# A change to a kernel

A Trainium2 kernel in Tile. Each change is traced through the code before it is run; then its result is given, and at the end why.

## The inputs

From the reference program:

~~~python
D_MODEL = 1024
BATCH = 1
SEQ = 256
DEPTH = 2
N_A_LAYERS = (DEPTH + 1) // 2
N_B_LAYERS = DEPTH - N_A_LAYERS
HEAD_DIM = 64
MEM_HEADS = 4
MEM_WIDTH = MEM_HEADS * HEAD_DIM
PRIMARY_WIDTH = D_MODEL - MEM_WIDTH
B_HEADS = PRIMARY_WIDTH // HEAD_DIM
CONV_CH = PRIMARY_WIDTH
CONV_WIDTH = 31
D_FF = 256 * ((8 * D_MODEL // 3 + 255) // 256)
MOBA_BLOCK = 256
MOBA_TOPK = 3
Q_CHUNK = 16
ROPE_THETA = 500000.0
ROPE_DIM = HEAD_DIM // 4
EPS = 1e-6
kernel_name = 'conformer_conv_moba_yoco_hybrid'
_drawn_inputs = setup_inputs
def setup_inputs(seed: int = 0) -> dict:
    key = jax.random.key(seed)
    it = iter(jax.random.split(key, 64))
    def w(shape, fan_in):
        return jax.random.normal(next(it), shape, jnp.float32) * fan_in ** -0.5
    def gain(shape):
        return 1.0 + 0.01 * jax.random.normal(next(it), shape, jnp.float32)
    def bias(shape):
        return 0.01 * jax.random.normal(next(it), shape, jnp.float32)
    x = jax.random.normal(next(it), (BATCH, SEQ, D_MODEL), jnp.float32)
    mem = jax.random.normal(next(it), (BATCH, 256, D_MODEL), jnp.float32)
    offsets = jax.random.randint(next(it), (BATCH, 1), 0, 8192, dtype=jnp.int32)
    positions = (offsets + jnp.arange(SEQ, dtype=jnp.int32)[None, :]).astype(jnp.int32)
    return {
        'x': x, 'mem': mem, 'positions': positions,
        'ffn1_norm_g': gain((DEPTH, D_MODEL)),
        'ffn1_w_gate': w((DEPTH, D_MODEL, D_FF), D_MODEL),
        'ffn1_w_up': w((DEPTH, D_MODEL, D_FF), D_MODEL),
        'ffn1_w_down': w((DEPTH, D_FF, D_MODEL), D_FF),
        'mix_norm_g': gain((DEPTH, D_MODEL)),
        'mem_norm_g': gain((DEPTH, D_MODEL)),
        'w_mem_kv': w((DEPTH, D_MODEL, 2 * MEM_WIDTH), D_MODEL),
        'mem_q_norm_g': gain((DEPTH, HEAD_DIM)),
        'mem_k_norm_g': gain((DEPTH, HEAD_DIM)),
        'w_o': w((DEPTH, PRIMARY_WIDTH + MEM_WIDTH, D_MODEL), PRIMARY_WIDTH + MEM_WIDTH),
        'ffn2_norm_g': gain((DEPTH, D_MODEL)),
        'ffn2_w_gate': w((DEPTH, D_MODEL, D_FF), D_MODEL),
        'ffn2_w_up': w((DEPTH, D_MODEL, D_FF), D_MODEL),
        'ffn2_w_down': w((DEPTH, D_FF, D_MODEL), D_FF),
        'a_w_in': w((N_A_LAYERS, D_MODEL, 2 * CONV_CH + MEM_WIDTH), D_MODEL),
        'a_dw_kernel': w((N_A_LAYERS, CONV_WIDTH, 1, CONV_CH), CONV_WIDTH),
        'a_dw_bias': bias((N_A_LAYERS, CONV_CH)),
        'a_ln_g': gain((N_A_LAYERS, CONV_CH)),
        'a_ln_b': bias((N_A_LAYERS, CONV_CH)),
        'kv_norm_g': gain((D_MODEL,)),
        'w_kv': w((D_MODEL, 2 * PRIMARY_WIDTH), D_MODEL),
        'k_norm_g': gain((HEAD_DIM,)),
        'b_w_in': w((N_B_LAYERS, D_MODEL, PRIMARY_WIDTH + MEM_WIDTH), D_MODEL),
        'b_q_norm_g': gain((N_B_LAYERS, HEAD_DIM)),
    }
def setup_inputs(seed=0):
    import zlib
    import numpy as np
    out = dict(_drawn_inputs(seed))
    spreads = {}
    factors = {'ffn1_norm_g': 8.0,
     'mix_norm_g': 8.0,
     'mem_norm_g': 8.0,
     'mem_q_norm_g': 8.0,
     'mem_k_norm_g': 8.0,
     'ffn2_norm_g': 8.0,
     'a_dw_bias': 35.936,
     'a_ln_g': 64.0,
     'a_ln_b': 64.0,
     'kv_norm_g': 34.272,
     'k_norm_g': 35.813,
     'b_q_norm_g': 38.359}
    for name, (base, spread) in spreads.items():
        noise = np.random.default_rng([zlib.crc32(name.encode()), seed]).standard_normal(out[name].shape)
        drawn = base * np.exp(spread * noise) if base else spread * noise
        out[name] = __import__('jax').numpy.asarray(drawn.astype(out[name].dtype))
    for name, factor in factors.items():
        out[name] = (out[name] * factor).astype(out[name].dtype)
    return out
~~~

## The kernel

This version passes the check below.

~~~python
from contextlib import ExitStack
import numpy as np
import concourse.bass as bass
import concourse.tile as tile
from concourse import mybir
from concourse._compat import with_exitstack
F32 = mybir.dt.float32
F32R = mybir.dt.float32r
BF16 = mybir.dt.bfloat16
I32 = mybir.dt.int32
AF = mybir.ActivationFunctionType
ALU = mybir.AluOpType
AX = mybir.AxisListType
P = 128
DM = 1024
KD = DM // P
SEQ = 256
NT = SEQ // P
DFF = 2816
KF = DFF // P
HD = 64
MEM_HEADS = 4
MW = MEM_HEADS * HD
PW = DM - MW
BH = PW // HD
NPAIR = BH // 2
CC = PW // P
TAPS = 31
PAD = TAPS - 1
ROT = 16
HALF = ROT // 2
EPS = 1e-6
SCALE = HD ** -0.5
CH = 2048
HC = 1024
NEG = -1e30
SPLIT_CHUNKS = 2
DVE_TAPS = (12, 31, 0, 31, 16, 4)
POOL_TAPS = (19, 0, 31, 0, 15, 0)
PE_TAPS = TAPS - DVE_TAPS[-1] - POOL_TAPS[-1]
MEM_AT = 9
LO_POOL = 4
Q_AT = 6
INV_FREQ = [float.fromhex(h) for h in (
    "0x1.0000000000000p+0", "0x1.8d27600000000p-3", "0x1.3411900000000p-5", "0x1.ddee9e0000000p-8",
    "0x1.72ba420000000p-10", "0x1.1f91f00000000p-12", "0x1.be21880000000p-15", "0x1.5a0f4e0000000p-17")]
TWO_PI = 6.283185307179586
PI_1 = 6.28125
PI_2 = 0.0019340515136718750
PI_3 = TWO_PI - PI_1 - PI_2
ROUND = 12582912.0
V_FFN1, V_MIX, V_MEM, V_FFN2, V_KV = 0, 16, 32, 48, 64
V_TAP = 72
V_CB = V_TAP + CC * TAPS
V_LG = V_CB + CC
V_LB = V_LG + CC
NV = V_LB + CC
TAP_PE = V_TAP + CC * TAPS - PE_TAPS
G_MQ, G_MK, G_K, G_Q = 0, 2, 4, 5
NG = 6
C_ID, C_MASK, C_FREQ = 0, P, 2 * P
NCONST = 2 * P + HALF
@with_exitstack
def tile_kernel(ctx: ExitStack, tc: tile.TileContext, w, xT, memT, pos, vec, hg, const, out):
    nc = tc.nc
    cp = ctx.enter_context(tc.tile_pool(name="cp", bufs=1))
    wp = ctx.enter_context(tc.tile_pool(name="wp", bufs=3))
    yp = ctx.enter_context(tc.tile_pool(name="yp", bufs=2))
    tp = ctx.enter_context(tc.tile_pool(name="tp", bufs=2))
    ps = ctx.enter_context(tc.tile_pool(name="ps", bufs=2, space=bass.MemoryType.PSUM))
    cst = cp.tile([P, NCONST], F32, name="cst")
    vt = cp.tile([P, NV], F32, name="vt")
    gt = cp.tile([P, NG * HD], F32, name="gt")
    pt = cp.tile([P, NT], I32, name="pt")
    x = cp.tile([P, KD, SEQ], F32, name="x")
    mT = cp.tile([P, KD, SEQ], F32, name="mT", tag="t8k")
    ident = cst[:, C_ID:C_ID + P]
    onec = cp.tile([P, 1], F32, name="onec")
    nc.vector.memset(onec, 1.0 / DM)
    warm = cp.tile([P, 1], F32, name="warm")
    nc.scalar.activation(warm, onec, AF.Silu)
    nc.scalar.dma_start(vt[:, :V_TAP], vec[:, :V_TAP])
    raw0 = wp.tile([P, CH], F32, name="raw0", tag="raw", bufs=3)
    nc.sync.dma_start(x[:, :2], xT[:, :2])
    nc.sync.dma_start(raw0[:, :HC // 2], w[0][:, :HC // 2])
    nc.sync.dma_start(x[:, 2:4], xT[:, 2:4])
    nc.sync.dma_start(raw0[:, HC // 2:HC], w[0][:, HC // 2:HC])
    nc.sync.dma_start(x[:, 4:6], xT[:, 4:6])
    nc.sync.dma_start(x[:, 6:], xT[:, 6:])
    nc.sync.dma_start(raw0[:, HC:], w[0][:, HC:])
    onel = cp.tile([P, 1], F32, name="onel")
    nc.vector.memset(onel, 1.0 / PW)
    onem = cp.tile([P, P], F32, name="onem")
    nc.vector.memset(onem, 1.0 / PW)
    mhalf = cp.tile([P, 16], F32, name="mhalf")
    nc.vector.memset(mhalf, -0.5)
    state = {"chunk": 0, "half": 0, "raw": None, "order": False, "last": None}
    def behind(i, other):
        tc.add_manual_dep(i.ins, other.ins.name,
                          mybir.DependencyInfo(mybir.DependencyClass.NoSync, mybir.DependencyReason.DATA),
                          reason="issue order")
    def in_order(i):
        if state["order"] and state["last"] is not None:
            behind(i, state["last"])
        state["last"] = i
    def tables(func):
        behind(nc.scalar.activation(warm, onec, func), state["func"])
    def mmul(*a, **k):
        i = nc.tensor.matmul(*a, **k)
        in_order(i)
        return i
    def transp(*a, **k):
        in_order(nc.tensor.transpose(*a, **k))
    def load_chunk(n):
        if n == 0:
            return raw0
        raw = wp.tile([P, CH], F32, name=f"raw{n}", tag="raw", bufs=3)
        if n < 3:
            nc.sync.dma_start(raw[:, :HC], w[n][:, :HC])
            state["sync"] = nc.sync.dma_start(raw[:, HC:], w[n][:, HC:])
        else:
            state["sync"] = nc.sync.dma_start(raw, w[n])
        return raw
    def raw_chunk():
        assert state["half"] == 0
        state["chunk"] += 1
        return load_chunk(state["chunk"] - 1)
    def half_chunk(lo_after=None):
        n, h = state["chunk"], state["half"]
        if h == 0:
            state["raw"] = load_chunk(n)
        raw = state["raw"][:, h * HC:(h + 1) * HC]
        wh = wp.tile([P, HC], F32R, name=f"wh{n}_{h}", tag="wh", bufs=4)
        wl = wp.tile([P, HC], F32R, name=f"wl{n}_{h}", tag="wl", bufs=4)
        q = HC // 2 if n == 0 and h == 0 else HC
        for c in range(0, HC, q):
            s = slice(c, c + q)
            state["act"] = nc.scalar.activation(wh[:, s], raw[:, s], AF.Copy)
            if lo_after is None:
                state["dve"] = nc.vector.tensor_tensor(wl[:, s], raw[:, s], wh[:, s].bitcast(F32), op=ALU.subtract)
        if lo_after is None:
            pass
        else:
            behind(nc.gpsimd.tensor_tensor(wl, raw, wh.bitcast(F32), op=ALU.subtract), lo_after)
        state["chunk"], state["half"] = (n, 1) if h == 0 else (n + 1, 0)
        return wh, wl
    def tiles_of(n_half, n_lo=0, lo_after=None):
        for n in range(n_half):
            wh, wl = half_chunk(lo_after if n < n_lo else None)
            for i in range(8):
                yield wh[:, i * P:(i + 1) * P], wl[:, i * P:(i + 1) * P]
    def mm3(o, wt, yh, yl, k, first, last):
        h, l = wt
        mmul(o, h, yh[:, k], start=first, stop=False)
        mmul(o, h, yl[:, k], start=False, stop=False)
        mmul(o, l, yh[:, k], start=False, stop=last)
    def mm_group(o, y):
        for k, wt in enumerate(tiles_of(1)):
            mm3(o[:, :SEQ], wt, y[0], y[1], k, k == 0, k == KD - 1)
    def mm3_tok(o, wh, wl, yh, yl, t, k, n, first, last):
        s = slice(t * P, (t + 1) * P)
        c = slice(k % 4 * n, (k % 4 + 1) * n)
        mmul(o, yh[:, k, s], wh[:, c], start=first, stop=False)
        mmul(o, yh[:, k, s], wl[:, c], start=False, stop=False)
        mmul(o, yl[:, k, s], wh[:, c], start=False, stop=last)
    def psum(name, tag="mm", bufs=4):
        return ps.tile([P, 512], F32, name=name, tag=tag, bufs=bufs)
    def y_tiles(name):
        return (yp.tile([P, KD, SEQ], F32R, name=name + "h", tag="yh"),
                yp.tile([P, KD, SEQ], F32R, name=name + "l", tag="yl"))
    def y_both(name):
        return y_tiles(name) + (yp.tile([P, KD, SEQ], F32, name=name + "w", tag="yl"),)
    def scaled_split(y, src, k, g, on_dve=False):
        if len(y) == 3:
            yh, yl, yw = y
            nc.scalar.activation(yw[:, k], src, AF.Copy, scale=vt[:, g + k:g + k + 1])
            nc.scalar.activation(yh[:, k], yw[:, k], AF.Copy)
            nc.vector.tensor_tensor(yl[:, k], yw[:, k], yh[:, k].bitcast(F32), op=ALU.subtract)
            return
        yh, yl = y
        if on_dve:
            nc.vector.tensor_scalar(yh[:, k], src, vt[:, g + k:g + k + 1], None, op0=ALU.mult)
        else:
            nc.scalar.activation(yh[:, k], src, AF.Copy, scale=vt[:, g + k:g + k + 1])
        nc.vector.scalar_tensor_tensor(yl[:, k], src, vt[:, g + k:g + k + 1], yh[:, k].bitcast(F32),
                                       op0=ALU.mult, op1=ALU.subtract)
    def square_sum(name, acc, src, first):
        if first:
            nc.scalar.activation(acc, src, AF.Square)
        else:
            sq = tp.tile([P, SEQ], F32, name=name, tag="sq")
            nc.scalar.activation(sq, src, AF.Square)
            nc.gpsimd.tensor_tensor(acc, acc, sq, op=ALU.add)
    def rstd_cols(name, acc):
        pr = psum(name + "p", "aux", 2)
        for i in range(NT):
            mmul(pr[:, i:i + 1], acc[:, i * P:(i + 1) * P], onec, start=True, stop=True)
        v = tp.tile([P, NT], F32, name=name + "v", tag="rv")
        nc.vector.tensor_scalar(v, pr[:, :NT], EPS, None, op0=ALU.add)
        state["stat"] = state["last"]
        r = tp.tile([P, NT], F32, name=name, tag="rc", bufs=3)
        nc.gpsimd.tensor_tensor(r, v, mhalf[:, :NT], op=ALU.pow)
        return r
    def bcast_rows(name, r):
        pb = psum(name + "p", "aux", 2)
        for i in range(NT):
            transp(pb[:, i * P:(i + 1) * P], r[:, i:i + 1].to_broadcast([P, P]), ident)
        state["rows"] = state["last"]
        rb = tp.tile([P, SEQ], F32, name=name, tag="rb")
        nc.vector.tensor_copy(rb, pb[:, :SEQ])
        return rb
    def norm_stats(name, acc):
        r = rstd_cols(name + "r", acc)
        return r, bcast_rows(name + "b", r)
    def new_acc(name):
        return tp.tile([P, SEQ], F32, name=name, tag="acc")
    def ffn(name, y, acc, nexts, store=False, both=False, hook=None, after=None):
        yh, yl = y
        hh = cp.tile([P, KF, SEQ], F32R, name=name + "hh", tag="hh")
        hl = cp.tile([P, KF, SEQ], F32R, name=name + "hl", tag="hl")
        rb, first = None, acc is None
        for j in range(KF):
            if hook and j > 1:
                with tc.issue_after(state["act"].ins), tc.issue_after(state["dve"].ins), \
                        tc.issue_after(state["sync"].ins):
                    hook(j)
            pg, pu = psum(f"{name}g{j}"), psum(f"{name}u{j}")
            for o in (pg, pu):
                if first and j == 1:
                    with tc.issue_after(state["stat" if o is pg else "rows"].ins):
                        mm_group(o, y)
                else:
                    mm_group(o, y)
                if acc is None:
                    acc = new_acc(name + "acc0")
                    with tc.issue_after(state["act"].ins):
                        nc.scalar.dma_start(cst, const)
                        for k in range(KD):
                            square_sum(f"{name}q0{k}", acc, x[:, k], k == 0)
            if rb is None:
                _, rb = norm_stats(name + "n", acc)
            g = tp.tile([P, SEQ], F32, name=f"{name}gs{j}", tag="g")
            nc.vector.tensor_tensor(g, pg[:, :SEQ], rb, op=ALU.mult)
            s = tp.tile([P, SEQ], F32, name=f"{name}s{j}", tag="s")
            state["func"] = nc.scalar.activation(s, g, AF.Silu)
            h = tp.tile([P, SEQ], F32, name=f"{name}h{j}", tag="h")
            nc.vector.tensor_tensor(h, pu[:, :SEQ], s, op=ALU.mult)
            nc.scalar.activation(hh[:, j], h, AF.Copy)
            nc.vector.tensor_tensor(hl[:, j], h, hh[:, j].bitcast(F32), op=ALU.subtract)
        if after:
            tables(after)
        ys = [(y_both if both else y_tiles)(f"{name}y{i}") for i in range(len(nexts))]
        acc = new_acc(name + "acc")
        it = tiles_of(KD * KF // 8)
        for m in range(KD):
            po = psum(f"{name}o{m}")
            for k in range(KF):
                mm3(po[:, :SEQ], next(it), hh, hl, k, k == 0, k == KF - 1)
            d = tp.tile([P, SEQ], F32, name=f"{name}d{m}", tag="g")
            nc.vector.scalar_tensor_tensor(d, po[:, :SEQ], 0.5, rb, op0=ALU.mult, op1=ALU.mult)
            nc.vector.tensor_tensor(x[:, m], d, x[:, m], op=ALU.add)
            if store:
                nc.sync.dma_start(out[m], x[:, m])
                continue
            for yy, g in zip(ys, nexts):
                scaled_split(yy, x[:, m], m, g)
            square_sum(f"{name}q{m}", acc, x[:, m], m == 0)
        return ys, acc
    def heads_norm(name, t, n):
        sq = tp.tile([P, MW], F32, name=name + "q", tag="sq")
        nc.scalar.activation(sq[:, :n * HD], t, AF.Square)
        ms = tp.tile([P, 4], F32, name=name + "m", tag="ms")
        nc.vector.tensor_reduce(ms[:, :n], sq[:, :n * HD].rearrange("p (h d) -> p h d", d=HD), axis=AX.X, op=ALU.add)
        return ms
    def rope(name, q3, t):
        n = q3.shape[1]
        a = tp.tile([P, 4, ROT], F32, name=name + "a", tag="ra")
        b = tp.tile([P, 4, ROT], F32, name=name + "b", tag="rbb")
        nc.vector.tensor_tensor(a[:, :n], q3[:, :, :ROT], cosT[:, t, None, :].to_broadcast([P, n, ROT]), op=ALU.mult)
        nc.vector.tensor_tensor(b[:, :n, :HALF], q3[:, :, HALF:ROT],
                                sinT[:, t, None, :HALF].to_broadcast([P, n, HALF]), op=ALU.mult)
        nc.vector.tensor_tensor(b[:, :n, HALF:], q3[:, :, :HALF],
                                sinT[:, t, None, HALF:].to_broadcast([P, n, HALF]), op=ALU.mult)
        nc.vector.tensor_tensor(q3[:, :, :ROT], a[:, :n], b[:, :n], op=ALU.add)
    def gain_b(g, n):
        return gt[:, None, g * HD:(g + 1) * HD].to_broadcast([P, n, HD])
    def to_heads_T(name, src, dst, pair0, t):
        pp = psum(name, "aux", 2)
        for i in range(2):
            transp(pp[:, i * P:(i + 1) * P], src[:, i * P:(i + 1) * P], ident)
        nc.scalar.activation(dst[:, pair0:pair0 + 2, t * P:(t + 1) * P],
                             pp[:, :2 * P].rearrange("p (a b) -> p a b", a=2), AF.Copy)
    def proj_tok(name, y, use):
        os_ = [psum(f"{name}{t}") for t in range(NT)]
        if len(y) == 3:
            raw = raw_chunk()
            for k in range(KD):
                for t in range(NT):
                    mmul(os_[t][:, :MW], y[2][:, k, t * P:(t + 1) * P], raw[:, k * MW:(k + 1) * MW],
                                     start=k == 0, stop=k == KD - 1)
            for t in range(NT):
                use(t, os_[t][:, :MW])
            return
        yh, yl = y[:2]
        for k in range(KD):
            if k % 4 == 0:
                wh, wl = half_chunk()
            for t in range(NT):
                mm3_tok(os_[t][:, :MW], wh, wl, yh, yl, t, k, MW, k == 0, k == KD - 1)
        for t in range(NT):
            use(t, os_[t][:, :MW])
    def keys(name, y, r, g, dst, pair0, rot):
        def use(t, o):
            tt = tp.tile([P, MW], F32, name=f"{name}t{t}", tag="tok")
            nc.scalar.activation(tt, o, AF.Copy, scale=r[:, t:t + 1])
            ms = heads_norm(f"{name}s{t}", tt, 4)
            v = tp.tile([P, 4], F32, name=f"{name}v{t}", tag="hv")
            nc.vector.tensor_scalar(v, ms, 1.0 / HD, EPS, op0=ALU.mult, op1=ALU.add)
            rk = tp.tile([P, 4], F32, name=f"{name}r{t}", tag="hr")
            nc.gpsimd.tensor_tensor(rk, v, mhalf[:, :4], op=ALU.pow)
            t3 = tt.rearrange("p (h d) -> p h d", d=HD)
            nc.vector.tensor_tensor(t3, t3, rk[:, :, None].to_broadcast([P, 4, HD]), op=ALU.mult)
            nc.gpsimd.tensor_tensor(t3, t3, gain_b(g, 4), op=ALU.mult)
            if rot:
                rope(f"{name}o{t}", t3, t)
            to_heads_T(f"{name}p{t}", tt, dst, pair0, t)
        proj_tok(name + "k", y, use)
    def values(name, y, r, dst, col0):
        def use(t, o):
            nc.scalar.activation(dst[:, t, col0:col0 + MW], o, AF.Copy, scale=r[:, t:t + 1])
        proj_tok(name + "v", y, use)
    def queries(name, y, r, g, dst, pair0, cdst, head0, rot, defer=None):
        def use(t, o):
            ms = heads_norm(f"{name}s{t}", o, 4)
            qg = tp.tile([P, MW], F32, name=f"{name}t{t}", tag="tok")
            q3 = qg.rearrange("p (h d) -> p h d", d=HD)
            nc.vector.tensor_tensor(q3, o.rearrange("p (h d) -> p h d", d=HD), gain_b(g, 4), op=ALU.mult)
            r2 = tp.tile([P, 1], F32, name=f"{name}r2{t}", tag="r2")
            nc.vector.tensor_scalar(r2, r[:, t:t + 1], r[:, t:t + 1], 1.0 / HD, op0=ALU.mult, op1=ALU.mult)
            v = tp.tile([P, 4], F32, name=f"{name}v{t}", tag="hv")
            nc.vector.tensor_scalar(v, ms, r2, EPS, op0=ALU.mult, op1=ALU.add)
            rq = tp.tile([P, 4], F32, name=f"{name}r{t}", tag="hr")
            nc.gpsimd.tensor_tensor(rq, v, mhalf[:, :4], op=ALU.pow)
            nc.vector.tensor_scalar(cdst[:, head0:head0 + 4, t], rq, r[:, t:t + 1], SCALE, op0=ALU.mult, op1=ALU.mult)
            if rot:
                rope(f"{name}o{t}", q3, t)
            def turn():
                to_heads_T(f"{name}p{t}", qg, dst, pair0, t)
            if defer is None:
                turn()
            else:
                defer.append(turn)
        proj_tok(name + "q", y, use)
    def attend_pair(name, qT, cq, head0, kT, v, vcol0, pair, cat, kc, causal):
        po = {}
        def steps(e):
            hs = slice(e * HD, (e + 1) * HD)
            h = head0 + e
            S = psum(f"{name}s{e}", "sc", 2)
            if causal:
                spans = ((0, P), (P, 3 * P))
                width = 3 * P
            else:
                spans = ((0, SEQ), (SEQ, 2 * SEQ))
                width = 2 * SEQ
            for t, (lo, hi) in enumerate(spans):
                mmul(S[:, lo:hi], qT[hs, pair, t * P:(t + 1) * P], kT[hs, pair, :hi - lo],
                     start=True, stop=not causal)
                if causal:
                    mmul(S[:, hi - P:hi], identb, maskb, start=False, stop=True)
            mx = tp.tile([P, NT], F32, name=f"{name}m{e}", tag="mx")
            if causal:
                for t, (lo, hi) in enumerate(spans):
                    nc.vector.tensor_reduce(mx[:, t:t + 1], S[:, lo:hi], axis=AX.X, op=ALU.max)
            else:
                nc.vector.tensor_reduce(mx, S.rearrange("p (t k) -> p t k", t=NT), axis=AX.X, op=ALU.max)
            nb = tp.tile([P, NT], F32, name=f"{name}n{e}", tag="nb")
            nc.vector.scalar_tensor_tensor(nb, mx, -1.0, cq[:, h, :], op0=ALU.mult, op1=ALU.mult)
            pr = tp.tile([P, 512], F32, name=f"{name}p{e}", tag="pr")
            sm = tp.tile([P, NT], F32, name=f"{name}u{e}", tag="sm")
            for t, (lo, hi) in enumerate(spans):
                state["func"] = nc.scalar.activation(pr[:, lo:hi], S[:, lo:hi], AF.Exp, bias=nb[:, t:t + 1],
                                     scale=cq[:, h, t:t + 1], accum_out=sm[:, t:t + 1])
            rs = tp.tile([P, NT], F32, name=f"{name}rs{e}", tag="rs")
            nc.vector.reciprocal(rs, sm)
            for t, (lo, hi) in enumerate(spans):
                nc.vector.tensor_scalar(pr[:, lo:hi], pr[:, lo:hi], rs[:, t:t + 1], None, op0=ALU.mult)
            yield
            pp = psum(f"{name}pp{e}", "aux", 2)
            if causal:
                blocks = ((0, 0), (P, P), (2 * P, 2 * P))
            else:
                blocks = ((0, 0), (P, 2 * P), (2 * P, P), (3 * P, 3 * P))
            for src, dst in blocks:
                transp(pp[:, dst:dst + P], pr[:, src:src + P], ident)
            pT = tp.tile([P, 512], F32, name=f"{name}t{e}", tag="pT")
            if e:
                nc.vector.tensor_copy(pT[:, :width], pp[:, :width])
            else:
                nc.scalar.activation(pT[:, :width], pp[:, :width], AF.Copy)
            yield
            if e == 0:
                po[0] = psum(name + "o")
            o = po[0]
            vc = slice(vcol0 + e * HD, vcol0 + (e + 1) * HD)
            mmul(o[hs, :SEQ], v[:, 0, vc], pT[:, :SEQ], start=True, stop=False)
            if causal:
                mmul(o[hs, P:SEQ], v[:, 1, vc], pT[:, SEQ:SEQ + P], start=False, stop=True)
            else:
                mmul(o[hs, :SEQ], v[:, 1, vc], pT[:, SEQ:], start=False, stop=True)
            if e == 1:
                ch, cl = cat
                nc.scalar.activation(ch[:, kc], o[:, :SEQ], AF.Copy)
                nc.vector.tensor_tensor(cl[:, kc], o[:, :SEQ], ch[:, kc].bitcast(F32), op=ALU.subtract)
            yield
        return steps(0), steps(1)
    def run(pair):
        for st in pair:
            for _ in st:
                pass
    def mem_prep(layer):
        y = y_tiles(f"my{layer}")
        for k in range(KD):
            scaled_split(y, mT[:, k], k, V_MEM + layer * KD)
        return y
    def mem_kv(layer, y, rm):
        kT = cp.tile([P, 2, SEQ], F32, name=f"mk{layer}", tag="mk")
        v = cp.tile([P, NT, MW], F32, name=f"mv{layer}", tag="mv")
        keys(f"mk{layer}", y, rm, G_MK + layer, kT, 0, False)
        values(f"mv{layer}", y, rm, v, 0)
        return kT, v
    def out_proj(name, cat, g, *lo):
        pos = [psum(f"{name}o{i}") for i in range(KD // 2)]
        o = [pos[m // 2][:, m % 2 * SEQ:(m % 2 + 1) * SEQ] for m in range(KD)]
        it = tiles_of(KD, *lo)
        first = {}
        def mm(m, k, last):
            (h, l), (yh, yl) = next(it), cat
            i = mmul(o[m], h, yh[:, k], start=m % 2 == 0 and k == CC, stop=False, skip_group_check=True)
            if k == CC:
                first[m] = i
                if m % 2:
                    behind(i, first[m - 1])
            mmul(o[m], h, yl[:, k], start=False, stop=False, skip_group_check=True)
            mmul(o[m], l, yh[:, k], start=False, stop=last, skip_group_check=True)
        for m in range(KD):
            for k in range(CC, KD):
                mm(m, k, False)
        yield
        ys = y_tiles(name + "y")
        acc = new_acc(name + "acc")
        for m in range(KD):
            for k in range(CC):
                mm(m, k, k == CC - 1)
            nc.vector.tensor_tensor(x[:, m], o[m], x[:, m], op=ALU.add)
            scaled_split(ys, x[:, m], m, g)
            square_sum(f"{name}q{m}", acc, x[:, m], m == 0)
        yield ys, acc
    y = y_tiles("y0")
    for k in range(KD):
        scaled_split(y, x[:, k], k, V_FFN1, k % 2 == 1)
    kv0 = []
    def prepare(j):
        if j == MEM_AT:
            my = mem_prep(0)
            kv0.extend(mem_kv(0, my, rm))
        if j >= 10:
            for i in range((j - 10) * 4, min((j - 9) * 4, PE_TAPS)):
                nc.scalar.activation(diag[:, i], ident, AF.Copy, scale=vt[:, TAP_PE + i:TAP_PE + i + 1])
        if j != 5:
            return
        nc.sync.dma_start(vt[:, V_TAP:], vec[:, V_TAP:])
        nc.sync.dma_start(pt, pos)
        nc.sync.dma_start(gt, hg)
        nc.sync.dma_start(mT, memT)
        nc.vector.tensor_copy(identb, ident)
        nc.vector.tensor_copy(maskb, cst[:, C_MASK:C_MASK + P])
        posf = cp.tile([P, NT], F32, name="posf")
        nc.vector.tensor_copy(posf, pt)
        ang = cp.tile([P, NT, HALF], F32, name="ang")
        for i in range(NT):
            nc.vector.tensor_scalar(ang[:, i], cst[:, C_FREQ:C_FREQ + HALF], posf[:, i:i + 1], None, op0=ALU.mult)
        for shift, dst in ((0.25, cosT), (0.0, sinT)):
            kk = tp.tile([P, NT, HALF], F32, name="kk", tag="kk")
            nc.vector.tensor_scalar(kk, ang, 1.0 / TWO_PI, shift, op0=ALU.mult, op1=ALU.add)
            nc.vector.tensor_scalar(kk, kk, ROUND, ROUND, op0=ALU.add, op1=ALU.subtract)
            rr = tp.tile([P, NT, HALF], F32, name="rr", tag="rr")
            nc.vector.scalar_tensor_tensor(rr, kk, -PI_1, ang, op0=ALU.mult, op1=ALU.add)
            nc.vector.scalar_tensor_tensor(rr, kk, -PI_2, rr, op0=ALU.mult, op1=ALU.add)
            nc.vector.scalar_tensor_tensor(rr, kk, -PI_3, rr, op0=ALU.mult, op1=ALU.add)
            if shift:
                nc.vector.tensor_scalar(rr, rr, TWO_PI / 4, None, op0=ALU.add)
            nc.vector.tensor_scalar(rr, rr, 3.1415925, -3.1415925, op0=ALU.min, op1=ALU.max)
            nc.scalar.activation(dst[:, :, HALF:], rr, AF.Sin)
            if shift:
                nc.vector.tensor_copy(dst[:, :, :HALF], dst[:, :, HALF:])
            else:
                nc.vector.tensor_scalar(dst[:, :, :HALF], dst[:, :, HALF:], -1.0, None, op0=ALU.mult)
        macc = tp.tile([P, SEQ], F32, name="macc", tag="macc", bufs=1)
        for k in range(KD):
            square_sum(f"mq{k}", macc, mT[:, k], k == 0)
        nc.vector.tensor_copy(rm, rstd_cols("rm_", macc))
    identb = cp.tile([P, P], BF16, name="identb")
    maskb = cp.tile([P, P], BF16, name="maskb")
    cosT = cp.tile([P, NT, ROT], F32, name="cosT")
    sinT = cp.tile([P, NT, ROT], F32, name="sinT")
    rm = cp.tile([P, NT], F32, name="rm")
    diag = cp.tile([P, PE_TAPS, P], F32, name="diag", tag="kv")
    (y,), acc = ffn("a", y, None, (V_MIX,), both=True, hook=prepare, after=AF.Sigmoid)
    hp = cp.tile([P, CC, PAD + SEQ], F32, name="hp", tag="hh")
    cv = cp.tile([P, CC, SEQ], F32, name="cv", tag="hl")
    nc.gpsimd.memset(hp[:, :, :PAD], 0.0)
    acc_p = [psum("cvp0", "aux", 2), psum("cvp1", "sc", 2)]
    last = psum("cvp2")
    tap = [[vt[:, V_TAP + c * TAPS + i:V_TAP + c * TAPS + i + 1] for i in range(TAPS)] for c in range(CC)]
    bias = [vt[:, V_CB + c:V_CB + c + 1] for c in range(CC)]
    rr = {}
    def whole_group(o, raw, i, ks):
        for k in ks:
            mmul(o[:, :SEQ], raw[:, (i * KD + k) * P:(i * KD + k + 1) * P], y[2][:, k], start=k == 0, stop=k == KD - 1)
    def glu_in(c):
        pa, pg = psum(f"ca{c}"), psum(f"cg{c}")
        if c == 0:
            mm_group(pa, y)
            state["order"] = True
            r = rstd_cols("cnr", acc)
            it = enumerate(tiles_of(1))
            for k, wt in it:
                mm3(pg[:, :SEQ], wt, y[0], y[1], k, k == 0, k == KD - 1)
                if k == 4:
                    rr["b"] = bcast_rows("cnb", r)
            rr["r"] = r
        elif c < SPLIT_CHUNKS:
            mm_group(pa, y)
            mm_group(pg, y)
        else:
            raw = raw_chunk()
            whole_group(pa, raw, 0, range(KD))
            whole_group(pg, raw, 1, range(KD))
        with tc.high_priority():
            g = tp.tile([P, SEQ], F32, name=f"cgs{c}", tag="g")
            nc.vector.tensor_tensor(g, pg[:, :SEQ], rr["b"], op=ALU.mult)
            s = tp.tile([P, SEQ], F32, name=f"cs{c}", tag="s")
            state["func"] = nc.scalar.activation(s, g, AF.Sigmoid)
            a = tp.tile([P, SEQ], F32, name=f"cas{c}", tag="h")
            nc.vector.tensor_tensor(a, pa[:, :SEQ], rr["b"], op=ALU.mult)
            nc.vector.tensor_tensor(hp[:, c, PAD:], a, s, op=ALU.mult)
    def win(c, i):
        return hp[:, c, i:i + SEQ]
    def conv(c):
        nd, np_ = DVE_TAPS[c], POOL_TAPS[c]
        bi = bias[c]
        if np_:
            nc.scalar.activation(cv[:, c], win(c, nd), AF.Identity, scale=tap[c][nd], bias=bias[c])
            for i in range(nd + 1, nd + np_):
                q = tp.tile([P, SEQ], F32, name=f"cq{c}_{i}", tag="cvq")
                nc.scalar.activation(q, win(c, i), AF.Copy, scale=tap[c][i])
                state["pool"] = nc.gpsimd.tensor_tensor(cv[:, c], cv[:, c], q, op=ALU.add)
            bi = None
        if nd:
            o = last[:, :SEQ] if c == CC - 1 else acc_p[c == 1][:, (c == 3) * SEQ:((c == 3) + 1) * SEQ]
            for i in range(nd):
                end = i == nd - 1 and bi is not None and c < CC - 1
                if i == 0 and c < CC - 1:
                    nc.vector.tensor_scalar(o, win(c, 0), tap[c][0], bi, op0=ALU.mult,
                                            op1=ALU.bypass if bi is None else ALU.add)
                else:
                    nc.vector.scalar_tensor_tensor(cv[:, c] if end else o, win(c, i), tap[c][i], o,
                                                   op0=ALU.mult, op1=ALU.add)
            if c == CC - 1:
                nc.scalar.activation(cv[:, c], o, AF.Identity, bias=bias[c])
            elif bi is None:
                nc.vector.tensor_tensor(cv[:, c], o, cv[:, c], op=ALU.add)
    qT = cp.tile([P, 2, SEQ], F32, name="q0T", tag="q0T")
    cq = cp.tile([P, MEM_HEADS, NT], F32, name="cq0", tag="cq")
    kT, v = kv0
    for c in range(CC):
        glu_in(c)
        if c < CC - 1:
            conv(c)
    tables(AF.Exp)
    taps5 = iter(range(PE_TAPS))
    def last_conv(n):
        for _, i in zip(range(n), taps5):
            mmul(last[:, :SEQ], diag[:, i], win(CC - 1, DVE_TAPS[-1] + i), start=i == 0, stop=i == PE_TAPS - 1)
    turns = []
    queries("mq0", y, rr["r"], G_MQ, qT, 0, cq, 0, False, turns)
    cat = y_tiles("cat0")
    heads = [st for pr_ in range(2)
             for st in attend_pair(f"am0{pr_}", qT, cq, 2 * pr_, kT, v, pr_ * P, pr_, cat, CC + pr_, False)]
    last_conv(12)
    for turn in turns:
        turn()
    last_conv(TAPS)
    with tc.high_priority():
        conv(CC - 1)
    next(heads[0])
    next(heads[1])
    pm = psum("lnm", "aux", 2)
    for c in range(CC):
        mmul(pm[:, :SEQ], onem, cv[:, c], start=c == 0, stop=c == CC - 1)
    with tc.high_priority():
        mean = tp.tile([P, SEQ], F32, name="mean", tag="mean", bufs=1)
        nc.vector.tensor_copy(mean, pm[:, :SEQ])
        sqs = []
        for c in range(CC):
            nc.vector.tensor_tensor(cv[:, c], cv[:, c], mean, op=ALU.subtract)
            sq = tp.tile([P, SEQ], F32, name=f"lq{c}", tag="lq", bufs=3)
            nc.scalar.activation(sq, cv[:, c], AF.Square)
            sqs.append(sq)
    next(heads[0])
    next(heads[2])
    next(heads[0])
    next(heads[1])
    next(heads[3])
    next(heads[1])
    with tc.high_priority():
        pv = psum("lnv", "aux", 2)
        for c in range(CC):
            for i in range(NT):
                mmul(pv[:, i:i + 1], sqs[c][:, i * P:(i + 1) * P], onel, start=c == 0 and i == 0,
                     stop=c == CC - 1, skip_group_check=True)
        vc = tp.tile([P, NT], F32, name="lnvc", tag="rv")
        nc.vector.tensor_scalar(vc, pv[:, :NT], EPS, None, op0=ALU.add)
        rl = tp.tile([P, NT], F32, name="lnr", tag="rc", bufs=3)
        nc.gpsimd.tensor_tensor(rl, vc, mhalf[:, :NT], op=ALU.pow)
    next(heads[2])
    next(heads[2])
    rlb = bcast_rows("lnb", rl)
    tables(AF.Silu)
    for c in range(CC):
        z = tp.tile([P, SEQ], F32, name=f"lz{c}", tag="g")
        nc.vector.tensor_tensor(z, cv[:, c], rlb, op=ALU.mult)
        p_ = tp.tile([P, SEQ], F32, name=f"lp{c}", tag="s")
        nc.scalar.activation(p_, z, AF.Silu, scale=vt[:, V_LG + c:V_LG + c + 1], bias=vt[:, V_LB + c:V_LB + c + 1])
        nc.scalar.activation(cat[0][:, c], p_, AF.Copy)
        nc.vector.tensor_tensor(cat[1][:, c], p_, cat[0][:, c].bitcast(F32), op=ALU.subtract)
    next(heads[3])
    next(heads[3])
    oproj = out_proj("oa", cat, V_FFN2, LO_POOL, state["pool"])
    next(oproj)
    state["order"] = False
    y, acc = next(oproj)
    (ykv, y), acc = ffn("b", y, acc, (V_KV, V_FFN1 + KD))
    rkv = rstd_cols("rkv", acc)
    kvs = cp.tile([P, 2 * NPAIR * SEQ], F32, name="kvs", tag="kv")
    kTs = kvs[:, :NPAIR * SEQ].rearrange("p (a s) -> p a s", a=NPAIR)
    vs = kvs[:, NPAIR * SEQ:].rearrange("p (t c) -> p t c", t=NT)
    for i in range(3):
        keys(f"sk{i}", ykv, rkv, G_K, kTs, 2 * i, True)
    for i in range(3):
        values(f"sv{i}", ykv, rkv, vs, i * MW)
    kv1 = []
    def prepare1(j):
        if j == MEM_AT:
            my = mem_prep(1)
            kv1.extend(mem_kv(1, my, rm))
    (y,), acc = ffn("c", y, acc, (V_MIX + KD,), hook=prepare1, after=AF.Exp)
    r = rstd_cols("rq", acc)
    qT = cp.tile([P, KD, SEQ], F32, name="q1T", tag="t8k")
    cq = cp.tile([P, BH + MEM_HEADS, NT], F32, name="cq1", tag="cq1")
    queries("mq1", y, r, G_MQ + 1, qT, NPAIR, cq, BH, False)
    for i in range(3):
        queries(f"bq{i}", y, r, G_Q, qT, 2 * i, cq, 4 * i, True)
    kT, v = kv1
    cat = y_tiles("cat1")
    mq = qT[:, NPAIR:]
    for pr_ in range(2):
        run(attend_pair(f"am1{pr_}", mq, cq, BH + 2 * pr_, kT, v, pr_ * P, pr_, cat, CC + pr_, False))
    for pr_ in range(NPAIR):
        run(attend_pair(f"ab{pr_}", qT, cq, 2 * pr_, kTs, vs, pr_ * P, pr_, cat, pr_, True))
    tables(AF.Silu)
    oproj = out_proj("ob", cat, V_FFN2 + KD)
    next(oproj)
    y, acc = next(oproj)
    ffn("d", y, acc, (), store=True)
    assert state["chunk"] * CH * P == w.shape[0] * CH * P, state
def _pack_weights(np_, d):
    parts = []
    def a_tiles(m, ks, ncol):
        return m.reshape(ks, P, ncol, P).transpose(1, 2, 0, 3)
    def chunks(t):
        t = t.reshape(P, -1, CH)
        parts.append(t.transpose(1, 0, 2))
    def pair(m0, m1, n):
        a, b = a_tiles(m0, KD, n), a_tiles(m1, KD, n)
        chunks(np_.stack([a, b], axis=2))
    def cols(m):
        n = m.shape[1] // MW
        chunks(m.reshape(KD, P, n, MW).transpose(1, 2, 0, 3))
    def out_w(m):
        t = a_tiles(m, KD, KD)
        chunks(t[:, :, CC:])
        chunks(t[:, :, :CC])
    def ffn_kv(which, layer, memory):
        pair(d[f"{which}_w_gate"][layer], d[f"{which}_w_up"][layer], KF)
        if memory:
            up = parts.pop()
            cols(d["w_mem_kv"][layer])
            kv = parts.pop()
            parts.append(np_.concatenate([up[:MEM_AT], kv, up[MEM_AT:]], axis=0))
        chunks(a_tiles(d[f"{which}_w_down"][layer], KF, KD))
    ffn_kv("ffn1", 0, True)
    w_in = d["a_w_in"][0]
    pair(w_in[:, :PW], w_in[:, PW:2 * PW], CC)
    up = parts.pop()
    cols(w_in[:, 2 * PW:])
    q = parts.pop()
    parts.append(np_.concatenate([up[:Q_AT], q, up[Q_AT:]], axis=0))
    out_w(d["w_o"][0])
    ffn_kv("ffn2", 0, False)
    cols(d["w_kv"])
    ffn_kv("ffn1", 1, True)
    b_in = d["b_w_in"][0]
    cols(np_.concatenate([b_in[:, PW:], b_in[:, :PW]], axis=1))
    out_w(d["w_o"][1])
    ffn_kv("ffn2", 1, False)
    return np_.ascontiguousarray(np_.concatenate(parts, axis=0))
def _pack_vectors(np_, d):
    def c(v):
        return v.reshape(-1, P).T
    parts = []
    for n in ("ffn1_norm_g", "mix_norm_g", "mem_norm_g", "ffn2_norm_g"):
        parts += [c(d[n][0]), c(d[n][1])]
    parts.append(c(d["kv_norm_g"]))
    taps = d["a_dw_kernel"][0, :, 0, :]
    parts.append(taps.reshape(TAPS, CC, P).transpose(2, 1, 0).reshape(P, CC * TAPS))
    parts += [c(d["a_dw_bias"][0]), c(d["a_ln_g"][0]), c(d["a_ln_b"][0])]
    return np_.ascontiguousarray(np_.concatenate(parts, axis=1))
def _constants(np_):
    c = np_.zeros((P, NCONST), np_.float32)
    c[:, C_ID:C_ID + P] = np_.eye(P, dtype=np_.float32)
    q, k = np_.arange(P)[:, None], np_.arange(P)[None, :]
    c[:, C_MASK:C_MASK + P] = np_.where(k <= q, 0.0, NEG)
    c[:, C_FREQ:] = np_.asarray(INV_FREQ, np_.float32)[None, :]
    return c
def kernel(**inputs):
    import concourse.bacc as bacc
    from concourse.bass_utils import run_bass_kernel_spmd
    d = {k: np.asarray(v) for k, v in inputs.items()}
    def tr(a):
        return np.ascontiguousarray(a[0].T.reshape(KD, P, SEQ).transpose(1, 0, 2))
    hg = np.concatenate([d["mem_q_norm_g"][0], d["mem_q_norm_g"][1], d["mem_k_norm_g"][0], d["mem_k_norm_g"][1],
                         d["k_norm_g"], d["b_q_norm_g"][0]])
    arrays = {
        "w": _pack_weights(np, d),
        "xT": tr(d["x"]),
        "memT": tr(d["mem"]),
        "pos": np.ascontiguousarray(d["positions"].reshape(NT, P).T),
        "vec": _pack_vectors(np, d),
        "hg": np.ascontiguousarray(np.broadcast_to(hg[None, :], (P, NG * HD))),
        "const": _constants(np),
    }
    nc = bacc.Bacc("TRN2", target_bir_lowering=False, num_devices=1)
    args = [nc.dram_tensor(f"in_{n}", a.shape, mybir.dt.from_np(a.dtype), kind="ExternalInput").ap()
            for n, a in arrays.items()]
    out = nc.dram_tensor("out", (KD, P, SEQ), F32, kind="ExternalOutput").ap()
    with tile.TileContext(nc, schedule_with_timeline_sim=True) as tc:
        tile_kernel(tc, *args, out)
    r = run_bass_kernel_spmd(nc, [{f"in_{n}": a for n, a in arrays.items()}], core_ids=[0])
    got = r.results[0]["out"]
    return np.ascontiguousarray(got.reshape(DM, SEQ).T)[None]
~~~

## The check

Each version is built for the chip and then run in the instruction-level simulator with its race detector on. The run must end, and the outputs must be finite and agree with the reference within bounds. A version can fail by a data race, a semaphore race, a deadlock, NaN or inf, wrong values, a read of memory that it has not written, or a refusal by the build. The simulator fills memory that was never written with NaN and refuses most reads of bytes that still belong to an earlier tile. Tile gives a tile its slot at its first write; tiles of one tag take their slots in the order in which the code first writes them, while other ready work may be reordered; a deadlock over slots is found when the kernel is built. The race detector takes semaphore waits and drains, with what follows from them, as order. Queue order serves between TensorE's matmuls and transposes, except in the row-tile case below; on another engine it does not order a compute instruction's write after an earlier compute instruction's read, whatever the distance. It also counts as data races, when nothing orders them, two engines on one PSUM bank and 32-partition quadrant, reads included; two matmuls from different row tiles of one tiling mode into one bank and quadrant; and two Pool instructions in which different Q7 cores both read or both write the same 16 partitions, the cores being counted from each operand's start partition. A wait on an engine's compute instruction covers its earlier compute instructions. Most reads of SBUF or PSUM bytes last written under another tensor's name are refused, padding included.

## Change 1, to the kernel above

~~~diff
--- before.py
+++ after.py
@@ -35,8 +35,8 @@
 HC = 1024
 NEG = -1e30
 SPLIT_CHUNKS = 2
-DVE_TAPS = (12, 31, 0, 31, 16, 4)
-POOL_TAPS = (19, 0, 31, 0, 15, 0)
+DVE_TAPS = (14, 31, 0, 31, 19, 0)
+POOL_TAPS = (17, 0, 31, 0, 12, 0)
 PE_TAPS = TAPS - DVE_TAPS[-1] - POOL_TAPS[-1]
 MEM_AT = 9
 LO_POOL = 4
@@ -430,8 +430,7 @@
         values(f"mv{layer}", y, rm, v, 0)
         return kT, v
     def out_proj(name, cat, g, *lo):
-        pos = [psum(f"{name}o{i}") for i in range(KD // 2)]
-        o = [pos[m // 2][:, m % 2 * SEQ:(m % 2 + 1) * SEQ] for m in range(KD)]
+        o = []
         it = tiles_of(KD, *lo)
         first = {}
         def mm(m, k, last):
@@ -443,9 +442,15 @@
                     behind(i, first[m - 1])
             mmul(o[m], h, yl[:, k], start=False, stop=False, skip_group_check=True)
             mmul(o[m], l, yh[:, k], start=False, stop=last, skip_group_check=True)
+        for m in range(0, KD, 2):
+            if m == KD - 2:
+                yield
+            po = psum(f"{name}o{m}")
+            o += [po[:, :SEQ], po[:, SEQ:]]
+            mm(m, CC, False)
+            mm(m + 1, CC, False)
         for m in range(KD):
-            for k in range(CC, KD):
-                mm(m, k, False)
+            mm(m, CC + 1, False)
         yield
         ys = y_tiles(name + "y")
         acc = new_acc(name + "acc")
@@ -567,9 +572,7 @@
                 else:
                     nc.vector.scalar_tensor_tensor(cv[:, c] if end else o, win(c, i), tap[c][i], o,
                                                    op0=ALU.mult, op1=ALU.add)
-            if c == CC - 1:
-                nc.scalar.activation(cv[:, c], o, AF.Identity, bias=bias[c])
-            elif bi is None:
+            if c < CC - 1 and bi is None:
                 nc.vector.tensor_tensor(cv[:, c], o, cv[:, c], op=ALU.add)
     qT = cp.tile([P, 2, SEQ], F32, name="q0T", tag="q0T")
     cq = cp.tile([P, MEM_HEADS, NT], F32, name="cq0", tag="cq")
@@ -588,12 +591,13 @@
     cat = y_tiles("cat0")
     heads = [st for pr_ in range(2)
              for st in attend_pair(f"am0{pr_}", qT, cq, 2 * pr_, kT, v, pr_ * P, pr_, cat, CC + pr_, False)]
-    last_conv(12)
+    last_conv(22)
     for turn in turns:
         turn()
     last_conv(TAPS)
     with tc.high_priority():
         conv(CC - 1)
+        nc.scalar.activation(cv[:, CC - 1], last[:, :SEQ], AF.Identity, bias=bias[CC - 1])
     next(heads[0])
     next(heads[1])
     pm = psum("lnm", "aux", 2)
@@ -605,29 +609,34 @@
         sqs = []
         for c in range(CC):
             nc.vector.tensor_tensor(cv[:, c], cv[:, c], mean, op=ALU.subtract)
-            sq = tp.tile([P, SEQ], F32, name=f"lq{c}", tag="lq", bufs=3)
+            sq = hp[:, c, PAD:]
             nc.scalar.activation(sq, cv[:, c], AF.Square)
             sqs.append(sq)
+    oproj = out_proj("oa", cat, V_FFN2, LO_POOL, state["pool"])
+    pv = psum("lnv", "aux", 2)
+    def sums(cs):
+        for c in cs:
+            for i in range(NT):
+                mmul(pv[:, i:i + 1], sqs[c][:, i * P:(i + 1) * P], onel, start=c == 0 and i == 0,
+                     stop=c == CC - 1, skip_group_check=True)
     next(heads[0])
     next(heads[2])
     next(heads[0])
     next(heads[1])
+    sums((0, 1))
     next(heads[3])
+    sums((2, 3))
     next(heads[1])
+    sums((4, 5))
     with tc.high_priority():
-        pv = psum("lnv", "aux", 2)
-        for c in range(CC):
-            for i in range(NT):
-                mmul(pv[:, i:i + 1], sqs[c][:, i * P:(i + 1) * P], onel, start=c == 0 and i == 0,
-                     stop=c == CC - 1, skip_group_check=True)
         vc = tp.tile([P, NT], F32, name="lnvc", tag="rv")
         nc.vector.tensor_scalar(vc, pv[:, :NT], EPS, None, op0=ALU.add)
         rl = tp.tile([P, NT], F32, name="lnr", tag="rc", bufs=3)
         nc.gpsimd.tensor_tensor(rl, vc, mhalf[:, :NT], op=ALU.pow)
-    next(heads[2])
-    next(heads[2])
-    rlb = bcast_rows("lnb", rl)
+    next(oproj)
     tables(AF.Silu)
+    with tc.high_priority():
+        rlb = bcast_rows("lnb", rl)
     for c in range(CC):
         z = tp.tile([P, SEQ], F32, name=f"lz{c}", tag="g")
         nc.vector.tensor_tensor(z, cv[:, c], rlb, op=ALU.mult)
@@ -635,9 +644,10 @@
         nc.scalar.activation(p_, z, AF.Silu, scale=vt[:, V_LG + c:V_LG + c + 1], bias=vt[:, V_LB + c:V_LB + c + 1])
         nc.scalar.activation(cat[0][:, c], p_, AF.Copy)
         nc.vector.tensor_tensor(cat[1][:, c], p_, cat[0][:, c].bitcast(F32), op=ALU.subtract)
+    next(heads[2])
     next(heads[3])
+    next(heads[2])
     next(heads[3])
-    oproj = out_proj("oa", cat, V_FFN2, LO_POOL, state["pool"])
     next(oproj)
     state["order"] = False
     y, acc = next(oproj)
@@ -672,6 +682,7 @@
     tables(AF.Silu)
     oproj = out_proj("ob", cat, V_FFN2 + KD)
     next(oproj)
+    next(oproj)
     y, acc = next(oproj)
     ffn("d", y, acc, (), store=True)
     assert state["chunk"] * CH * P == w.shape[0] * CH * P, state
@@ -690,7 +701,7 @@
         chunks(m.reshape(KD, P, n, MW).transpose(1, 2, 0, 3))
     def out_w(m):
         t = a_tiles(m, KD, KD)
-        chunks(t[:, :, CC:])
+        chunks(t[:, :, CC:].transpose(0, 2, 1, 3))
         chunks(t[:, :, :CC])
     def ffn_kv(which, layer, memory):
         pair(d[f"{which}_w_gate"][layer], d[f"{which}_w_up"][layer], KF)
~~~

### Trace

1. Hunks in order.
   - `DVE_TAPS`, `POOL_TAPS`: channel block 5 becomes (0, 0), so `PE_TAPS` = 31. This touches `diag` (tag "kv"), `TAP_PE` and the taps of c = 0 and 4.
   - `out_proj`: PSUM tiles (tag "mm") are made pair by pair, an extra `yield` comes before the fourth, and the tile order becomes k outer, m inner.
   - `conv`: the ACT write of `cv[:, 5]` leaves the function.
   - `last_conv(12)` becomes 22, and the ACT write of `cv[:, CC - 1]` from `last` stands at the call site.
   - Layernorm squares go into `hp[:, c, PAD:]` instead of tag "lq". `pv` (tag "aux") is filled by `sums` in three parts.
   - `next(oproj)` moves before the bcast; heads 2 and 3 finish after the SiLU loop.
   - "ob" gets a second `next`.
   - `out_w` transposes the packed tiles of k ≥ `CC`.

2. Taps: 14+17, 31+0, 0+31, 31+0 and 19+12 all give 31. For c = 5, `diag[:, i]` for i = 0..30 needs tap columns `V_TAP + 155 + i`. `TAP_PE` = `V_TAP` + 186 − 31 = `V_TAP` + 155, which matches. The fill `range((j - 10) * 4, min((j - 9) * 4, PE_TAPS))` gives 0..3 at j = 10, 16..19 at j = 14 and 28..30 at j = 17; j = 18 gives an empty range. `ffn` runs to j = 21, so all 31 are written. `vt[:, V_TAP:]` is loaded at j = 5. Closed.

3. Space: `diag` is 31·512 = 15872 bytes per partition against 27·512 = 13824. `kvs` in the same tag needs 12288, so the tag grows 2048. Tag "lq" with three 1024-byte slots disappears. The net is 1024 bytes less.

4. Conv for c = 5: `np_` = 0 and `nd` = 0, so `conv(CC - 1)` emits nothing. Is `last` complete before ACT reads it? `zip(range(n), taps5)` has the range first, so when it ends no tap is swallowed. The first call takes 0..21, the second 22..30. `start=i == 0` hits tap 0 and `stop` hits i = 30. The window is `win(5, 0 + i)`, whose last slice is 30:286, inside PAD+SEQ = 286. The interleaved `turn()` transposes target "aux" banks, so they clear no bits in `last`. The new activation reads `last[:, :SEQ]` and writes `cv[:, 5]` with the bias before the `pm` matmuls read it. No DVE instruction accumulates into `last` any more, so no wait went missing with it. Closed.

5. For c = 4, `o` is `acc_p[0][:, 0:256]`, begun at i = 0 by `tensor_scalar` with `bypass`, continued by 18 more taps, then added onto `cv`. ACT and Pool do taps 19..30, started by the Identity with the bias. For c = 0 the same happens with 14 and 17. Each tap is used once and the bias once.

6. Squares in `hp`: could the ACT write to `hp[:, c, 30:286]` overtake a reader of the windows? Readers are ACT and DVE for c < 5, PE for c = 5. Each square reads `cv[:, c]` after `mean` is subtracted, and `mean` comes from `pm`, which reads all six finished `cv` blocks. All window reads feed those blocks: the ACT copies through `cvq` and Pool, the DVE chains through `acc_p`, the PE taps through `last`. So data dependences precede the write, and Tile also tracks the write after read on `hp`. `sqs[c][:, i * P:(i + 1) * P]` slices an F32 SBUF access pattern of 128 columns by 128 partitions, a legal stationary operand. It was written under the name `hp`, so no bytes of another tile are read. The next "hh" tile is in `ffn("b", ...)`, whose writes must wait for `sums((4, 5))`, earlier in PE order. No cycle.

7. `pv` bits: only c = 0, i = 0 has `start`. The Trainium skill's PSUM page says such a matmul clears the bits of the whole bank in its quadrants. Column 1 at c = 0 therefore overwrites and later ones add. Between the three calls the matmuls of heads 3 and 1 go to "sc" and "mm" tiles, so no other `start` touches this bank. Order among the parts is kept by `in_order`, since `state["order"]` is true.

8. "aux" has two slots. First writes in order: `lnm`, head 0 `pp`, head 1 `pp`, `lnv`, `lnbp`, head 2 `pp`, head 3 `pp`. `lnm` ends with the `mean` copy. Both early `pp` end with their pT copies, needing nothing later on PE. `lnv` is held through the sums, during which no new "aux" tile is first written: head 3 stage 1 takes "sc", head 1 stage 3 only writes the "mm" tile. `vc` frees it. No cycle.

9. "mm" has four slots. Would the three early `out_proj` tiles starve the attention output? First writes: `mq0q0`, `mq0q1`, `cvp2`, `am00o`, then `oa` for m = 0, 2, 4, then `am01o`, then `oa` for m = 6. When the fifth is asked for, both query tiles have been consumed; `cvp2` is released by the Identity, and `am00o` by head 1's two evacuations into `cat`. The three `oa` tiles then stay live, leaving one slot. `am01o` takes it in head 2 stage 3, and head 3 stage 3 evacuates it. Only afterwards does the second `next(oproj)` open the m = 6 tile. The yield at `m == KD - 2` stands before that `psum` and its matmul. Four slots suffice.

10. Data for the early part: `mm(m, CC, False)` reads `cat` index 6, written by head 1 (pair 0, `kc` = `CC`). Index 7 is read only by `mm(m, CC + 1, False)`, after heads 2 and 3 finish. Indices 0..5 come after the second yield, when the SiLU loop has written them. Closed.

11. Weight order: `t[:, :, CC:]` is (P, 8, 2, P) and its transpose (P, 2, 8, P), one 2048-column chunk of 16 tiles. The kernel takes m = 0..7 at k = 6, then m = 0..7 at k = 7. Half 0 serves the first eight, of which six are drawn before the yield; no other weight call lies between. The remaining 48 tiles keep the m, k order. In total 64 tiles = 8 halves, and `wh`/`wl` have four slots. Both layers use `out_w` and the same generator.

12. Bits of the `oa` banks: m even has `start` at k = `CC`, m + 1 follows through `behind(i, first[m - 1])`. For m = 6 the bank carries stale bits of `am01o` in all quadrants; the M = 128 `start` clears them all, and m = 7 then overwrites. k = 7 adds, and `stop` falls at k = 5. In "ob", where `in_order` adds no edge, the `behind` edge and accesses to the same tile give the order.

13. "sc", "pr" and "pT" have two slots. Head 2 stage 1 comes after head 0 stage 2, and head 3 stage 1 after head 1 stage 2, so both old `pr` tiles are free. The late order h2 s2, h3 s2, h2 s3, h3 s3 holds two `pT` tiles after heads 0 and 1 released theirs. Different row tiles of a pair keep separate S banks, and a reuse of a bank follows the Exp reads.

14. Generator counts: "oa" gets two plain `next` and then the one that yields `ys, acc`; "ob" the same. `tables(AF.Silu)` hangs behind the last Exp, head 3 stage 1, already traced. The Pool lo-splits hang behind `state["pool"]`, the c = 4 addition, earlier in the code. The pow for `rl` depends on `vc` only, so neither waits on the other in a ring.

15. Weighing: no fault was found. The riskiest new access is the Square writing over the `hp` windows, closed by `sq` depending on `mean`, which needs every `cv` block. Next is the "mm" budget, closed by the yield at `m == KD - 2`. The forecast is that the version passes; what remains is scheduler behaviour over slots under `high_priority`.

Verdict before the run: it passes the check (chance of passing: 87 in 100).

### Result

The version passed the check.

## Why change 1 passed

A near version deadlocked:

~~~text
DeadlockException: Deadlock detected!
Tile raw47_3817 (needed by I-3818, InstDMACopy from kernel.py::122) is waiting for a slot of tag 'raw' of pool 'wp' (bufs=3); all of that tag's slots are held by raw44_3581, raw45_3657, raw46_3737.
Tile am01o_3475 (needed by I-3476, InstMatmult from kernel.py::109) is waiting for a slot of tag 'mm' of pool 'ps' (bufs=4); all of that tag's slots are held by oao0_3385, oao1_3386, oao2_3387, oao3_3388.
Tile wh44_1_3623 (needed by I-3625, InstActivation from kernel.py::138) is waiting for a slot of tag 'wh' of pool 'wp' (bufs=4); all of that tag's slots are held by wh42_1_3482, wh43_0_3515, wh43_1_3547, wh44_0_3583.
[cut]
~~~

From that version to this one:

~~~diff
--- before.py
+++ after.py
@@ -431,6 +431,5 @@
         return kT, v
     def out_proj(name, cat, g, *lo):
-        pos = [psum(f"{name}o{i}") for i in range(KD // 2)]
-        o = [pos[m // 2][:, m % 2 * SEQ:(m % 2 + 1) * SEQ] for m in range(KD)]
+        o = []
         it = tiles_of(KD, *lo)
         first = {}
@@ -444,8 +443,14 @@
             mmul(o[m], h, yl[:, k], start=False, stop=False, skip_group_check=True)
             mmul(o[m], l, yh[:, k], start=False, stop=last, skip_group_check=True)
-        for k in range(CC, KD):
-            for m in range(KD):
-                mm(m, k, False)
-            yield
+        for m in range(0, KD, 2):
+            if m == KD - 2:
+                yield
+            po = psum(f"{name}o{m}")
+            o += [po[:, :SEQ], po[:, SEQ:]]
+            mm(m, CC, False)
+            mm(m + 1, CC, False)
+        for m in range(KD):
+            mm(m, CC + 1, False)
+        yield
         ys = y_tiles(name + "y")
         acc = new_acc(name + "acc")
~~~

The riskiest place is tag "mm" with `bufs=4`. `next(oproj)` now runs before heads 2 and 3 finish, while `am01o` still needs a slot. An output-projection tile is released only after `nc.vector.tensor_tensor(x[:, m], o[m], x[:, m], op=ALU.add)`. That add needs the k = 7 products, which read `cat` index 7, and index 7 is evacuated from `am01o`. This version opens only m = 0, 2, 4 first: `if m == KD - 2: yield` stands before `po = psum(f"{name}o{m}")`. One slot is left for `am01o`, and m = 6 takes it after head 3 has evacuated it.

The near version's first stage ran `for m in range(KD)` at k = `CC`, so all four tiles were first written before its yield. The message says so: `am01o_3475` waits while `oao0_3385`, `oao1_3386`, `oao2_3387` and `oao3_3388` hold every slot. The `raw47` and `wh44_1` waits are likely weight prefetch backed up behind the same stall. In the kernel before change 1 the up-front `pos` was harmless, because `next(oproj)` followed every head.

The deciding rule comes from the code and the message: a tile takes its slot at its first write and keeps it until its last accessor. The deadlock arises while building, so nothing reaches a chip.

The trace in hindsight. The forecast was right. Step 9 decided it: it counted three early projection tiles plus `am01o` as four slots and placed the yield before the fourth projection tile. Step 10 supplied the data dependence on `cat` index 7. The pass settles the slot order under `high_priority` that step 15 left open, for this build; it also agrees with the reuse of `hp` in step 6 and the weight order in step 11. Neither is thereby shown on a chip (not run).

To carry over. When matmuls that open long-lived PSUM accumulators are moved ahead of work that feeds them, list the first writes of that tag in code order and check that a slot remains for each tile the accumulators wait on.
